# A change to a kernel

A Trainium2 kernel in Tile. Each change is traced through the code before it is run; then its result is given, and at the end why.

## The inputs

From the reference program:

~~~python
D_MODEL = 1024
BATCH = 1
SEQ = 256
DEPTH = 2
N_MIXERS = 2
N_ATTN_LAYERS = (DEPTH + 1) // 2
N_SSM_LAYERS = DEPTH // 2
D_FF = 2816
ATTN_HEADS = 16
ATTN_HEAD_DIM = 64
KV_RANK = 256
IDX_HEADS = 8
IDX_HEAD_DIM = 64
TOPK_MAX = 256
Q_BLOCK = 128
ATTN_Q_DIM = ATTN_HEADS * ATTN_HEAD_DIM
ATTN_IN = ATTN_Q_DIM + KV_RANK + IDX_HEADS * IDX_HEAD_DIM + IDX_HEAD_DIM + IDX_HEADS
SSM_INNER = 2 * D_MODEL
SSM_HEAD_DIM = 64
SSM_HEADS = SSM_INNER // SSM_HEAD_DIM
SSM_GROUPS = 4
SSM_STATE = 128
SSM_CONV = 4
SSM_CHUNK = 128
SSM_CONV_DIM = SSM_INNER + 2 * SSM_GROUPS * SSM_STATE
SSM_IN = SSM_INNER + SSM_CONV_DIM + SSM_HEADS
DEEPNORM_ALPHA = (2.0 * DEPTH) ** 0.25
DEEPNORM_BETA = (8.0 * DEPTH) ** -0.25
LN_EPS = 1e-5
RMS_EPS = 1e-6
kernel_name = 'hybrid_dsa_ssd_macaron_deepnorm'
~~~

The reference program's inputs, by name, type and shape:

~~~text
x: float32 [1, 256, 1024]
ln_g: float32 [2, 3, 1024]
ln_b: float32 [2, 3, 1024]
ffn1_w_in: float32 [2, 1024, 5632]
ffn1_w_out: float32 [2, 2816, 1024]
ffn2_w_in: float32 [2, 1024, 5632]
ffn2_w_out: float32 [2, 2816, 1024]
attn_w_in: float32 [1, 1024, 1864]
attn_kv_norm: float32 [1, 256]
attn_w_uk: float32 [1, 16, 64, 256]
attn_w_uv: float32 [1, 16, 256, 64]
attn_w_out: float32 [1, 1024, 1024]
ssm_w_in: float32 [1, 1024, 5152]
ssm_conv_w: float32 [1, 4, 3072]
ssm_conv_b: float32 [1, 3072]
ssm_dt_bias: float32 [1, 32]
ssm_a_log: float32 [1, 32]
ssm_d: float32 [1, 32]
ssm_norm_g: float32 [1, 2048]
ssm_w_out: float32 [1, 2048, 1024]
~~~

## The kernel

This version passes the check below. Parts that the changes do not touch are left out, as marked.

~~~python
from contextlib import ExitStack
import numpy as np
import concourse.bass as bass
import concourse.tile as tile
from concourse import mybir
from concourse._compat import with_exitstack
from concourse.masks import make_identity
F32 = mybir.dt.float32
F32R = mybir.dt.float32r
AF = mybir.ActivationFunctionType
ALU = mybir.AluOpType
AX = mybir.AxisListType
D = 1024
SEQ = 256
DEPTH = 2
DK = D // 128
FF = 2816
NJ = FF // 128
HEADS = 16
HD = 64
KVR = 256
IH = 8
TOPK = 64
INNER = 2048
SH = 32
SG = 4
ALPHA = (2.0 * DEPTH) ** 0.25
LN_EPS = 1e-5
RMS_EPS = 1e-6
MASKED = -1e30
TAKEN = -3e38
OQ, OC, OQI, OKI, OWI = 0, 1024, 1280, 1792, 1856
OZ, OXS, OB, OCC, ODT = 0, 2048, 4096, 4608, 5120
NA_ATTN = KVR + IH + HD
class Plan:
    def __init__(self):
        self.raws, self.forms = [], []
    def raw(self, a):
        self.raws.append(a)
        return len(self.raws) - 1
    def form(self, r):
        self.forms.append((r, None, False))
        return r
    def append(self, a):
        return self.form(self.raw(a))
    def sum(self, r, other, dma=False):
        self.forms.append((r, other, dma))
WIDE = 2
LAG = 6
FIRST = (8, 12, 16)
SEVEN = (4, 8, 12, 16)
MOST = 2500
def ffn_steps(seven):
    steps, j, o = [], 2 * WIDE, 0
    while j < NJ:
        kind, n = ('S', 4) if j in seven else ('R', 1)
        j += n
        outs = list(range(o, min(o + 4, max(o, j - LAG))))
        o += len(outs)
        steps.append((kind, j - n, outs))
    assert o == NJ - LAG, o
    return steps
def ffn_units(ws, wi, wo, wide, lag, seven, last=True):
    def colblk(c0):
        return wi[:, c0:c0 + 128]
    def ktile(blk):
        n = blk.shape[1]
        return blk.reshape(DK, 128, n).transpose(1, 0, 2)
    def out_unit(j):
        ws.append(wo[j * 128:(j + 1) * 128])
# ... lines 71 to 76 left out
    def quarter(j, kh):
        blk = np.concatenate([wi[:, j * 128:(j + 2) * 128], wi[:, FF + j * 128:FF + (j + 2) * 128]], axis=1)
        t = ktile(blk)
        return [t[:, k:k + 2].reshape(128, -1) for k in (4 * kh, 4 * kh + 2)]
    for kind, j, outs in ffn_steps(seven):
        if kind == 'S':
            few = len(outs) < 4
            outs = [None] * (4 - len(outs)) + outs
            def out():
                o = outs.pop(0)
                if o is not None:
                    out_unit(o)
            b11 = [ws.append(a) for a in quarter(j, 0)]
            b12 = [ws.raw(a) for a in quarter(j + 2, 0)]
            for i in range(2):
                ws.sum(b11[i], b12[i])
            out()
            b22 = [ws.raw(a) for a in quarter(j + 2, 1)]
            if not few:
                for r in b22:
# ... lines 97 to 103 left out
            for i in range(2):
                ws.sum(b12[i], b22[i], True)
            b21 = [ws.append(a) for a in quarter(j, 1)]
            out()
# ... lines 108 to 117 left out
def a_units(ws, blk, per):
    t = blk.reshape(DK, 128, -1).transpose(1, 0, 2)
    for k in range(0, DK, per):
        n = min(per, DK - k)
        ws.append(t[:, k:k + n].reshape(128, -1))
def b_units(ws, wi, c0, n):
    for c in range(c0, c0 + n * 128, 128):
        ws.append(wi[:, c:c + 128].reshape(DK, 128, 128).transpose(1, 0, 2).reshape(128, -1))
# ... lines 126 to 139 left out
    def zcol(g):
        return wi[:, OZ + g * 512:OZ + (g + 1) * 512]
    def out(g, k0, k1):
        for k in range(4 * g + k0, 4 * g + k1):
            ws.append(wo[k * 128:(k + 1) * 128])
    def xs(g, i0, i1):
        b_units(ws, wi, OXS + g * 512 + i0 * 128, i1 - i0)
# ... lines 147 to 160 left out
WARM = 3
FILL = 2
def all_units(v):
    ws = Plan()
    ffn_units(ws, v['ffn1_w_in'][0], v['ffn1_w_out'][0], WIDE, LAG, FIRST)
    attn_units(ws, v['attn_w_in'][0], v['attn_w_uk'][0], v['attn_w_uv'][0], v['attn_w_out'][0])
    ffn_units(ws, v['ffn2_w_in'][0], v['ffn2_w_out'][0], WIDE, LAG, SEVEN, False)
    ffn_units(ws, v['ffn1_w_in'][1], v['ffn1_w_out'][1], WIDE, LAG, SEVEN, False)
    ssd_units(ws, v['ssm_w_in'][0], v['ssm_w_out'][0])
    ffn_units(ws, v['ffn2_w_in'][1], v['ffn2_w_out'][1], WIDE, LAG, SEVEN, False)
    return ws
class Weights:
    def __init__(self, nc, raw_tile, split_pool, src, widths, forms, slots, raws):
        self.nc, self.raw_tile, self.sp, self.src = nc, raw_tile, split_pool, src
        self.widths, self.forms, self.slots, self.raws = widths, forms, slots, raws
        self.offs = np.concatenate([[0], np.cumsum(np.array(widths) * 128)]).tolist()
        self.n, self.nraw = len(forms), len(widths)
        self.loaded = self.summed = self.made = self.done = self.dead = self.debt = 0
        self.defer = False
        self.scale = {}
        self.raw, self.hl, self.late = {}, {}, []
        self.uses = {}
        self.added, self.prior = set(), {}
        self.adds = [u for u, f in enumerate(forms) if f[2]]
        last = {}
        for u, f in enumerate(forms):
            self.prior[u] = last.get(f[0], (-1, None))
            last[f[0]] = (u, u)
            if f[1] is not None:
                last[f[1]] = (last.get(f[1], (-1, None))[0], u)
            for r in f[:2]:
                if r is not None:
                    self.uses[r] = self.uses.get(r, 0) + 1
    def parts(self, u):
        w = self.widths[self.forms[u][0]]
        return [(0, w // 2), (w // 2, w // 2)] if u == 0 else [(0, w)]
    def load(self):
        r = self.loaded
        w = self.widths[r]
        t = self.raw_tile("raw")
        for c, n in self.parts(0) if r == 0 else [(0, w)]:
            self.nc.sync.dma_start(t[:, c:c + n], bass.AP(tensor=self.src.tensor, offset=self.offs[r] + c,
                                                          ap=[[w, 128], [1, n]]))
        self.raw[r] = t
        self.loaded += 1
    def used(self, r):
        self.uses[r] -= 1
        if not self.uses[r]:
            self.raw.pop(r)
            self.dead += 1
    def owe(self, cols):
        self.debt += cols
    def product(self):
        self.debt = max(self.debt - 2400, 0)
    def add(self, u):
        r, other, _ = self.forms[u]
        self.nc.gpsimd.dma_start(self.raw[r], self.raw[other], accum_op=ALU.add)
        self.used(other)
        self.added.add(u)
        self.adds.remove(u)
    def early(self):
        for u in self.adds[:8]:
            r, other, _ = self.forms[u]
            form, use = self.prior[u]
            if max(r, other) < self.loaded and max(form, -1) < self.made and form not in self.late \
                    and (use is None or use < self.summed):
                self.add(u)
    def sum(self):
        u = self.summed
# ... lines 230 to 232 left out
        if other is not None and u not in self.added:
# ... lines 234 to 236 left out
            if dma:
                self.add(u)
            else:
                self.nc.vector.tensor_add(self.raw[r], self.raw[r], self.raw[other])
                self.owe(self.widths[r])
                self.used(other)
        self.summed += 1
    def sums(self, ahead=2):
        self.early()
        while self.summed < min(self.n, self.made + ahead):
            u = self.summed
            form = self.prior[u][0]
            if self.forms[u][1] is not None and u not in self.added and (form >= self.made or form in self.late):
                return
            self.sum()
        self.early()
    def make(self, between=None):
        nc, u = self.nc, self.made
        r = self.forms[u][0]
        if self.summed <= u:
            self.sum()
        raw = self.raw[r]
        w = self.widths[r]
        h = self.sp.tile([128, 1024], F32R, name=f"wh{u}", tag="wh", bufs=self.slots)
        lo = self.sp.tile([128, 1024], F32R, name=f"wl{u}", tag="wl", bufs=self.slots)
        for c, n in self.parts(u):
            if u in self.scale:
                nc.scalar.activation(h[:, c:c + n], raw[:, c:c + n], AF.Copy, scale=self.scale[u])
            else:
                nc.scalar.copy(h[:, c:c + n], raw[:, c:c + n])
            if between:
                nc.vector.tensor_sub(lo[:, c:c + n], raw[:, c:c + n], h[:, c:c + n].bitcast(F32))
                if not c:
                    between()
        if between:
            self.used(r)
        else:
            self.late.append(u)
        self.hl[u] = (h, lo)
        self.made += 1
        self.owe(w)
    def lows(self, keep=0):
        while len(self.late) > max(keep, 0):
            u = self.late.pop(0)
            h, lo = self.hl[u]
            r = self.forms[u][0]
            raw = self.raw[r]
            for c, n in self.parts(u):
                s = slice(c, c + n)
                if u in self.scale:
                    self.nc.vector.scalar_tensor_tensor(lo[:, s], raw[:, s], self.scale[u], h[:, s].bitcast(F32),
                                                        op0=ALU.mult, op1=ALU.subtract)
                else:
                    self.nc.vector.tensor_sub(lo[:, s], raw[:, s], h[:, s].bitcast(F32))
            self.used(r)
        self.prefetch()
    def prefetch(self):
        while self.loaded < self.nraw and self.loaded < self.dead + self.raws:
            self.load()
    def highs(self, n=1):
        while n and self.made < self.n and self.made < self.done + self.slots:
            self.make()
            n -= 1
    def pump(self, n=1, now=False, most=None):
        now = now or not self.defer
        if not now:
            self.lows()
        while n and self.made < self.n and self.made < self.done + self.slots:
            if most is not None and self.debt > most and self.made > self.done + 5:
                break
            self.make()
            n -= 1
        if now:
            self.lows()
        else:
            self.sums()
    def get(self, u):
        while self.made <= u:
            assert self.made < self.done + self.slots, (u, self.done)
            self.make()
        if u in self.late:
            self.lows(len(self.late) - 1 - self.late.index(u))
        return self.hl[u]
    def retire(self, upto):
        for u in [u for u in self.hl if u < upto]:
            self.free(u)
    def free(self, u):
        self.hl.pop(u)
        self.done += 1
def head_banks(n, per, base=0):
    return [[base + b + p + 2 * i for i in range(per)] for b in range(0, n, 2 * per) for p in range(2)]
def bcast_rows(ap, off, n):
    return bass.AP(tensor=ap.tensor, offset=ap.offset + off, ap=[[0, 128], [1, n]])
@with_exitstack
def trunk_kernel(ctx: ExitStack, tc: tile.TileContext, widths, forms, x, ln_g, ln_b, wts, kvg, convp,
                 dt_bias, a_log, d_skip, norm_g, out):
    nc = tc.nc
    SLOTS, RAWS = 10, 4
    consts = ctx.enter_context(tc.tile_pool(name="consts", bufs=1))
    ring = ctx.enter_context(tc.tile_pool(name="ring", bufs=1))
    wk = ctx.enter_context(tc.tile_pool(name="wk", bufs=1))
    dram = ctx.enter_context(tc.tile_pool(name="dram", bufs=1, space=bass.MemoryType.DRAM))
    psum = ctx.enter_context(tc.tile_pool(name="psum", bufs=1, space=bass.MemoryType.PSUM))
    ctx.enter_context(tc.manual_schedule())
    cnt = [0]
    def nm(s):
        cnt[0] += 1
        return f"{s}_{cnt[0]}"
    def f4(s):
        return wk.tile([128, 1024], F32, name=nm(s), tag="f4", bufs=12)
    def f2(s):
        return wk.tile([128, 512], F32, name=nm(s), tag="f2", bufs=9)
    def f1(s):
        return wk.tile([128, 256], F32, name=nm(s), tag="f1", bufs=6)
    def r2(s):
        return wk.tile([128, 512], F32R, name=nm(s), tag="r2", bufs=10)
    def tiny(s, n=32):
        return wk.tile([128, n], F32, name=nm(s), tag=f"tiny{n}", bufs=14 if n == 32 else 4)
    def consts_w(s):
        return wk.tile([128, 64], F32, name=nm(s), tag="sp" + s, bufs=1)
    def pmm():
        return psum.tile([128, 512], F32, name=nm("pmm"), tag="pmm", bufs=2)
    spare = [0]
    def pspare(n):
        spare[0] = (spare[0] + 1) % (n + 2)
        if spare[0] < 2:
            return pmm()
        a, b = divmod(spare[0] - 2, 2)
        return psum.tile([128, 512], F32, name=nm("psp"), tag=f"acc{a}{b}", bufs=1)
    def ptr():
        return psum.tile([128, 512], F32, name=nm("ptr"), tag="ptr", bufs=2)
    W = Weights(nc, f4, ring, wts, widths, forms, SLOTS, RAWS)
    xs_ = [consts.tile([128, D], F32, name=f"x{t}") for t in range(2)]
    def load_x(eng, t, hf):
        c = slice(hf * 512, (hf + 1) * 512)
        eng.dma_start(xs_[t][:, c], x[0, t * 128:(t + 1) * 128, c])
# ... lines 373 to 380 left out
    half = consts.tile([128, 1], F32, name="half")
    nc.vector.memset(half, 0.5)
    nc.scalar.activation(half, half, AF.Silu)
    ident = consts.tile([128, 128], F32, name="ident")
    make_identity(nc, ident)
    warm = ptr()
    def warm_up(n):
        for i in range(n):
            nc.tensor.transpose(warm[:, (i % 4) * 128:(i % 4 + 1) * 128], ident, ident)
    warm_up(10)
    tri = consts.tile([128, 128], F32, name="tri")
    nc.gpsimd.memset(tri, 1.0)
    nc.gpsimd.affine_select(tri, tri, pattern=[[1, 128]], compare_op=ALU.is_ge, fill=0.0,
                            base=0, channel_multiplier=-1)
    after = consts.tile([128, 128], F32, name="after")
    nc.gpsimd.memset(after, 1.0)
    nc.gpsimd.affine_select(after, after, pattern=[[-1, 128]], compare_op=ALU.is_gt, fill=0.0,
                            base=0, channel_multiplier=1)
    cbias = consts.tile([128, 128], F32, name="cbias")
    nc.gpsimd.memset(cbias, 0.0)
    nc.gpsimd.affine_select(cbias, cbias, pattern=[[-1, 128]], compare_op=ALU.is_ge, fill=MASKED,
                            base=0, channel_multiplier=1)
    mhalf = consts.tile([128, 1], F32, name="mhalf")
    nc.gpsimd.memset(mhalf, -0.5)
    kvg_sb = consts.tile([128, 2], F32, name="kvg_sb")
    nc.gpsimd.dma_start(kvg_sb, kvg)
    convp_sb = consts.tile([128, 5, 24], F32, name="convp_sb")
    nc.gpsimd.dma_start(convp_sb, convp)
    dtb = consts.tile([128, SH], F32, name="dtb")
    nc.gpsimd.dma_start(dtb, bcast_rows(dt_bias, 0, SH))
    al = consts.tile([128, SH], F32, name="al")
    nc.gpsimd.dma_start(al, bcast_rows(a_log, 0, SH))
    ng_sb = consts.tile([128, 16], F32, name="ng_sb")
    nc.gpsimd.dma_start(ng_sb, norm_g)
    dsk = consts.tile([128, SH], F32, name="dsk")
    nc.gpsimd.dma_start(dsk, bcast_rows(d_skip, 0, SH))
    def rsqrt_pool(src, eps):
        n = src.shape[1]
        e = tiny("rse")
        nc.gpsimd.tensor_scalar(e[:, :n], src, float(eps), None, op0=ALU.add)
        o = tiny("rs")
        nc.gpsimd.tensor_tensor(o[:, :n], e[:, :n], mhalf.to_broadcast([128, n]) if n > 1 else mhalf, op=ALU.pow)
        return o[:, :n]
    def split_psum(H, L, ps):
        nc.scalar.copy(H, ps)
        nc.vector.tensor_sub(L, ps, H.bitcast(F32))
    def mm3(ps, lh, ll, rh, rl, first, last, on=False):
        nc.tensor.matmul(ps, lh, rh, start=first, stop=False, skip_group_check=on)
        nc.tensor.matmul(ps, lh, rl, start=False, stop=False, skip_group_check=on)
        nc.tensor.matmul(ps, ll, rh, start=False, stop=last, skip_group_check=on)
    class XT:
        def __init__(self, ff=False):
            self.ff, self.ps, self.forms = ff, {}, {}
            self.HL = wk.tile([128, DK, 2 * SEQ], F32R, name=nm("xT"), tag="xT", bufs=1)
            self.H, self.L = self.HL[:, :, :SEQ], self.HL[:, :, SEQ:]
        def fill(self, t, hfs=(0, 1)):
            for hf in hfs:
                if self.ff:
                    ps = self.ps[t, hf] = psum.tile([128, 512], F32, name=nm("pxT"), tag=f"acc{t}{hf}", bufs=1)
                else:
                    ps = ptr()
                for i in range(4):
                    k = 4 * hf + i
                    nc.tensor.transpose(ps[:, i * 128:(i + 1) * 128], xs_[t][:, k * 128:(k + 1) * 128], ident)
                sl = (slice(None), slice(4 * hf, 4 * hf + 4), slice(t * 128, (t + 1) * 128))
                split_psum(self.H[sl], self.L[sl], ps.rearrange("p (k t) -> p k t", k=4))
        def sums(self, i):
# ... lines 448 to 450 left out
            def high(name, o):
                self.forms[name] = [wk.tile([128, 512], F32R, name=nm("xf"), tag="f2", bufs=9) for _ in range(2)]
                nc.scalar.copy(self.forms[name][0], o)
            def low(name, o):
                nc.vector.tensor_sub(self.forms[name][1], o, self.forms[name][0].bitcast(F32))
            if i == 0:
                nc.scalar.copy(b, self.ps[1, 0])
            elif i == 1:
                nc.vector.tensor_sub(a, b, self.ps[1, 1])
                nc.vector.tensor_sub(b, self.ps[0, 0], b)
# ... lines 461 to 476 left out
        def side(self, name):
            if name in self.forms:
                H, L = self.forms[name]
                return lambda k: (H[:, k * 128:(k + 1) * 128], L[:, k * 128:(k + 1) * 128])
            t, c = int(name[1]) - 1, int(name[2]) - 1
            sl = slice(t * 128, (t + 1) * 128)
            return lambda k: (self.H[:, 4 * c + k, sl], self.L[:, 4 * c + k, sl])
    def load_ln(i):
        g, b = f4("lng"), f4("lnb")
        nc.gpsimd.dma_start(g, bcast_rows(ln_g, i * D, D))
        nc.gpsimd.dma_start(b, bcast_rows(ln_b, i * D, D))
        return g, b
    def layernorm(t, acc, c, gb, store=False, rest=None, mid=None, pre=None):
        g, b = gb
        st = tiny("st")
        x_ = xs_[t]
        def add(c0, c1, a):
            nc.vector.scalar_tensor_tensor(x_[:, c0:c1], a, c / ALPHA, x_[:, c0:c1], op0=ALU.mult, op1=ALU.add)
        w = D // 2 if rest is None else D // 4
# ... lines 496 to 510 left out
        def center(sl):
            nc.vector.scalar_tensor_tensor(x_[:, sl], x_[:, sl], mv[:, 0:1], g[:, sl],
                                           op0=ALU.subtract, op1=ALU.mult)
        def scale(sl):
            nc.vector.scalar_tensor_tensor(x_[:, sl], x_[:, sl], rstd, b[:, sl], op0=ALU.mult, op1=ALU.add)
            if store:
                nc.sync.dma_start(out[0, t * 128:(t + 1) * 128, sl], x_[:, sl])
# ... lines 518 to 526 left out
    def accs(only=None):
        return {t: [psum.tile([128, 512], F32, name=nm("acc"), tag=f"acc{t}{h}", bufs=1) for h in range(2)]
                for t in range(2) if only in (None, t)}
    def proj_a(ps, xT, t, u0, n, per, retire, k0=0, k1=DK):
        for k in range(k0, k1):
            H, L = W.get(u0 + k // per)
            c = (k % per) * n
            sl = slice(t * 128, (t + 1) * 128)
            mm3(ps, xT.H[:, k, sl], xT.L[:, k, sl], H[:, c:c + n], L[:, c:c + n], k == 0, k == DK - 1)
            if retire and (k % per == per - 1 or k == DK - 1):
                W.retire(u0 + k // per + 1)
    def proj_b(ps, xT, u, retire=True):
        H, L = W.get(u)
        for k in range(DK):
            c = slice(k * 128, (k + 1) * 128)
            mm3(ps, H[:, c], L[:, c], xT.H[:, k, :], xT.L[:, k, :], k == 0, k == DK - 1)
        if retire:
            W.retire(u + 1)
    def proj_w(ps, xT, u):
        H, L = W.get(u)
        for k in range(DK):
            nc.tensor.matmul(ps, H[:, k * 128:(k + 1) * 128], xT.HL[:, k, :], start=k == 0, stop=False)
        for k in range(DK):
            nc.tensor.matmul(ps[:, :SEQ], L[:, k * 128:(k + 1) * 128], xT.H[:, k, :], start=False, stop=k == DK - 1)
        W.retire(u + 1)
    def out_k(acc, t, lh, ll, u, first, last):
        H, L = W.get(u)
        for hf in range(2):
            c = slice(hf * 512, (hf + 1) * 512)
            mm3(acc[t][hf], lh, ll, H[:, c], L[:, c], first, last)
    def tail(acc, c, gb, ks, u, lhs, first, last, hook=None, early=0, ff=False):
# ... lines 558 to 564 left out
        for t in range(2):
            for s, (i, hf) in enumerate(order[t]):
# ... lines 567 to 571 left out
                H, L = W.get(u + i)
# ... lines 573 to 583 left out
            if t and last:
                rest = pmm()[:, :256]
                for q, ps in enumerate((acc[t][1][:, :256], rest)):
                    ws = slice(512 + q * 256, 768 + q * 256)
                    for i, k in enumerate(ks):
                        H, L = W.get(u + i)
# ... lines 590 to 597 left out
    def ffn(xT, u0, ln_i, first=False, last=False, ff=False, seven_at=SEVEN):
        W.raws = 7
        W.defer = False
        W.debt = 0
# ... lines 602 to 606 left out
        def later(f, d=1):
            while len(queue) < d:
                queue.append([])
            queue[d - 1].append(f)
        def items():
            for f in queue.pop(0) if queue else []:
                f()
        def step(n=2):
            items()
            W.pump(n, most=MOST)
        ready = {}
        def tr(w):
            pt = psum.tile([128, 512], F32, name=nm("pht"), tag=f"acc1{w}", bufs=1) if w < WIDE else ptr()
            for t in range(2):
                h = ready.pop((t, w))
                for i in range(2):
                    nc.tensor.transpose(pt[:, i * 256 + t * 128:i * 256 + (t + 1) * 128], h[:, i * 128:(i + 1) * 128],
                                        ident)
            nc.scalar.copy(hH[w], pt)
            return lambda: nc.vector.tensor_sub(hL[w], pt, hH[w].bitcast(F32))
        def glu(t, w, c, sil=None):
            g, h = (c[:, :256], c[:, 256:]) if sil is None else (sil, f1("h"))
            nc.scalar.activation(g, c[:, :256], AF.Silu)
            def mul():
                nc.vector.tensor_mul(h, c[:, 256:], g)
                W.owe(800)
                ready[t, w] = h
                if (1 - t, w) in ready:
                    later(lambda: later(tr(w)), 5 - 2 * w if w < WIDE and not first else 2)
            later(mul)
        def wide(t, w, ps, k0, k1):
            proj_a(ps, xT, t, u + 4 * w, 512, 2, t == 1, k0, k1)
# ... lines 639 to 687 left out
        W.defer = True
        u += 4 * WIDE
        acc = {}
        def lhs(j, t):
            s = slice((j % 2) * 256 + t * 128, (j % 2) * 256 + (t + 1) * 128)
            return hH[j // 2][:, s], hL[j // 2][:, s]
        def out_pieces(jjs):
            nonlocal u
            for jj in jjs:
                if not acc:
                    acc.update(accs())
                for t in range(2):
                    out_k(acc, t, *lhs(jj, t), u, jj == 0, False)
                W.product()
                u += 1
                W.retire(u)
                step()
        def product(ps, name, first):
            nonlocal u
            side = xT.side(name)
            for k in range(4):
                H, L = W.get(u + k // 2)
                c = slice((k % 2) * 512, (k % 2 + 1) * 512)
                mm3(ps, *side(k), H[:, c], L[:, c], first and not k, k == 3, not first)
            u += 2
            W.product()
            W.retire(u)
        def one(j):
# ... lines 716 to 719 left out
            H, L = [a[j // 2][:, (j % 2) * 256:(j % 2 + 1) * 256] for a in (hH, hL)]
            g, h = f1("gate"), f1("h")
            def half(o):
                nonlocal u
                ps = bank()
                proj_w(ps, xT, u)
                W.product()
                u += 1
                nc.scalar.copy(o, ps[:, SEQ:])
                return lambda: nc.vector.tensor_add(o, ps[:, :SEQ], o)
            def mul():
                nc.vector.tensor_mul(h, h, g)
                W.owe(1400)
                later(lambda: nc.scalar.copy(H, h))
                later(lambda: nc.vector.tensor_sub(L, h, H.bitcast(F32)), 2)
# ... lines 735 to 740 left out
        def seven(j, outs):
            few = len(outs) < 4
            outs = [None] * (4 - len(outs)) + outs
            def out():
                o = outs.pop(0)
                if o is not None:
                    out_pieces([o])
# ... lines 748 to 750 left out
            X, Y, Z = pmm(), ptr() if few else pmm(), None
            c1, c2 = f4("c1"), f4("c2")
            p1, u2, u3, y5 = c1[:, :512], c1[:, 512:], c2[:, :512], c2[:, 512:]
            def c12():
                nc.vector.tensor_sub(u2, Y, u2)
                W.owe(600)
                later(lambda: glu(0, w + 1, u2))
            def c22():
                nc.vector.tensor_sub(y5, y5, u3)
                W.owe(600)
                later(lambda: glu(1, w + 1, y5))
            def c11():
                nc.vector.tensor_add(p1, Z, p1)
                W.owe(600)
                later(lambda: glu(0, w, p1))
# ... lines 766 to 789 left out
            Z = ptr()
# ... lines 791 to 809 left out
    def attention(xT, u, ln_i):
# ... lines 811 to 813 left out
        lt, ki, qs, ss = {}, {}, {}, {}
        uq = u + 3
        def latent(t):
            ps = pmm()
            proj_a(ps[:, :NA_ATTN], xT, t, u, NA_ATTN, 3, t == 1)
            lt[t] = f2("lt")
            nc.scalar.copy(lt[t][:, :NA_ATTN], ps[:, :NA_ATTN])
            sq = f1("sq")
            ss[t] = tiny("ss")
            nc.scalar.activation(sq, lt[t][:, :KVR], AF.Square, accum_out=ss[t][:, 0:1])
        def latent_norm(t):
            nc.vector.tensor_scalar(ss[t][:, 1:2], ss[t][:, 0:1], 1.0 / KVR, None, op0=ALU.mult)
            rc = rsqrt_pool(ss[t][:, 1:2], RMS_EPS)
            ki[t] = f1("ki")
            nc.vector.tensor_copy(ki[t][:, :128].rearrange("p (a d) -> p a d", a=2),
                                  lt[t][:, KVR + IH:NA_ATTN][:, None, :].to_broadcast([128, 2, HD]))
            wi = lt[t][:, KVR:KVR + IH]
            nc.vector.tensor_scalar(wi, wi, IH ** -0.5, None, op0=ALU.mult)
            nc.vector.tensor_scalar(lt[t][:, :KVR], lt[t][:, :KVR], rc, None, op0=ALU.mult)
        def qi_wide(t, k0, k1, ps):
            proj_a(ps, xT, t, uq, 512, 2, t == 1, k0, k1)
            if k1 == DK:
                qs[t] = f2("qs")
                nc.scalar.copy(qs[t], ps)
# ... lines 838 to 852 left out
        def qi_tr(t):
            pt = ptr()
            for i in range(4):
                nc.tensor.transpose(pt[:, i * 128:(i + 1) * 128], qs[t][:, i * 128:(i + 1) * 128], ident)
            nc.scalar.copy(qiT.rearrange("p (k t) -> p k t", k=4)[:, :, t * 128:(t + 1) * 128],
                           pt.rearrange("p (k t) -> p k t", k=4))
# ... lines 859 to 866 left out
        W.raws = 4
        W.defer = True
# ... lines 869 to 911 left out
        def topk(t, r0, r1):
            nk = 128 * (t + 1)
            sc = score[t]
            for r in range(r0, r1):
                m8 = tiny("m8")
                nc.vector.max(out=m8[:, :8], in_=sc[:, :nk])
                nc.vector.match_replace(out=sc[:, :nk], in_to_replace=m8[:, :8], in_values=sc[:, :nk],
                                        imm_value=TAKEN)
            if r1 == TOPK // 8:
                m = mb[t] = f1("mb")
                nc.vector.tensor_scalar(m[:, :nk], sc[:, :nk], -2e38, MASKED, op0=ALU.is_gt, op1=ALU.mult)
                nc.vector.tensor_add(m[:, nk - 128:nk], m[:, nk - 128:nk], cbias)
# ... lines 924 to 927 left out
        def q_tile(i):
            ps = pspare(2)
            uu = u + i if i < 4 else u + 4 + i
            proj_b(ps[:, :256], xT, uu, False)
            nc.scalar.copy(qv[i // 4][:, i % 4, :], ps[:, :256])
            W.free(uu)
            W.pump(2 if i < 4 else 1)
        def k_pair(m2):
            ps = pspare(2)
            for i in range(2):
                m = 2 * m2 + i
                for r in range(2):
                    H, L = W.get(uk + r)
                    c = slice(m * 128, (m + 1) * 128)
                    rs = slice(r * 256, (r + 1) * 256)
                    mm3(ps[:, i * 256:(i + 1) * 256], H[:, c], L[:, c], cT[0][:, rs], cT[1][:, rs], r == 0, r == 1)
            nc.scalar.copy(kT[m2 // 2][:, (m2 % 2) * 512:(m2 % 2 + 1) * 512], ps)
        def v_half(t, hf):
            ps = pspare(2)
            c = slice(hf * 512, (hf + 1) * 512)
            for r in range(2):
                H, L = W.get(uv + r)
                s = slice(r * 256 + t * 128, r * 256 + (t + 1) * 128)
                mm3(ps, cT[0][:, s], cT[1][:, s], H[:, c], L[:, c], r == 0, r == 1)
            nc.scalar.copy(v[t][:, c], ps)
        sums = [tiny("sums") for _ in range(2)]
        rsum = [tiny("rsum") for _ in range(2)]
        oT, po, lgs, pTs = {}, {}, {}, {}
        def pair_heads(t, hf, b):
            return head_banks(8, 512 // (128 * (t + 1)), 8 * hf)[2 * b:2 * b + 2]
        def logits(t, hf, b, now=True):
            hss = pair_heads(t, hf, b)
            nk, per = 128 * (t + 1), len(hss[0])
# ... lines 961 to 981 left out
        def exps(t, hs, lg, mx):
            nk = 128 * (t + 1)
            for i, h in enumerate(hs):
                c = slice(i * nk, (i + 1) * nk)
                nc.scalar.activation(lg[:, c], lg[:, c], AF.Exp, bias=mx[:, h:h + 1], scale=-1.0,
                                     accum_out=sums[t][:, h:h + 1])
        def normalise(t, hf, b):
            hss = pair_heads(t, hf, b)
            nk = 128 * (t + 1)
            s = slice(hss[0][0], hss[1][-1] + 1)
            nc.vector.reciprocal(rsum[t][:, s], sums[t][:, s])
            for q in range(2):
                for i, h in enumerate(hss[q]):
                    c = slice(i * nk, (i + 1) * nk)
                    nc.vector.tensor_scalar(lgs[t, hf, b][q][:, c], lgs[t, hf, b][q][:, c], rsum[t][:, h:h + 1], None,
                                            op0=ALU.mult)
        def p_tr(t, hf, b):
            pTs[t, hf, b] = []
            for lg in lgs.pop((t, hf, b)):
                pt = ptr()
                for i in range(4):
                    nc.tensor.transpose(pt[:, i * 128:(i + 1) * 128], lg[:, i * 128:(i + 1) * 128], ident)
                pT = f2("pT")
                nc.scalar.copy(pT, pt)
                pTs[t, hf, b].append(pT)
        def pv(t, hf, b):
            hss = pair_heads(t, hf, b)
            if not b:
                po[t, hf] = psum.tile([128, 512], F32, name=nm("po"), tag=f"acc1{hf}", bufs=1)
            pT = pTs.pop((t, hf, b))
            for i in range(len(hss[0])):
                for kt in range(t + 1):
                    for q in range(2):
                        h = hss[q][i]
                        p0, j = (h % 2) * 64, h % 8 // 2
                        nc.tensor.matmul(po[t, hf][p0:p0 + 64, j * 128:(j + 1) * 128], v[kt][:, h * 64:(h + 1) * 64],
                                         pT[q][:, (i * (t + 1) + kt) * 128:(i * (t + 1) + kt + 1) * 128],
                                         start=kt == 0, stop=kt == t)
        def o_split(t, hf):
            oT[t, hf] = (r2("oH"), r2("oL"))
            split_psum(*oT[t, hf], po[t, hf])
        def lhs(k, t):
            s = slice((k % 4) * 128, (k % 4 + 1) * 128)
            H, L = oT[t, k // 4]
            return H[:, s], L[:, s]
        def out_part(k, hf, t):
            if not acc:
                acc.update(accs(0))
            H, L = W.get(uo + k)
            cs = slice(hf * 512, (hf + 1) * 512)
            mm3(acc[t][hf], *lhs(k, t), H[:, cs], L[:, cs], k == 0, k == 7)
        def out_both(k, t):
            for hf in range(2):
                out_part(k, hf, t)
# ... lines 1036 to 1104 left out
        W.raws = 7
# ... lines 1106 to 1112 left out
        acc[1] = [psum.tile([128, 512], F32, name=nm("acc"), tag="acc10", bufs=1)]
# ... lines 1114 to 1119 left out
        acc[1].append(psum.tile([128, 512], F32, name=nm("acc"), tag="acc11", bufs=1))
# ... lines 1121 to 1125 left out
        for hf in range(2):
            for k in range(4, 8):
                if hf and k == 4:
                    nxt = XT(True)
                    nxt.fill(0)
                    W.lows()
# ... lines 1132 to 1138 left out
    def ssd(xT, u, ln_i):
# ... lines 1140 to 1143 left out
        scr = dram.tile([2, SH, 128], F32, name="scr")
        p = nc.gpsimd
        ab, r, rr, s = (consts_w(n) for n in ("ab", "r", "rr", "s"))
        e = ab
        def soft_a():
            for t in range(2):
                v = dtr[:, t * 32:(t + 1) * 32]
                p.tensor_add(v, v, dtb)
            p.tensor_scalar(ab, dtr, 0.0, None, op0=ALU.min)
            p.tensor_scalar(dt, dtr, 0.0, None, op0=ALU.max)
            p.tensor_sub(ab, ab, dt)
        def soft_b():
            nc.scalar.activation(e, ab, AF.Exp)
            nc.scalar.activation(abc, al, AF.Exp)
            p.tensor_scalar(r, e, 2.0, None, op0=ALU.add)
            nc.vector.reciprocal(r, r)
            p.tensor_mul(r, r, e)
            p.tensor_mul(rr, r, r)
            p.tensor_scalar(s, rr, 2.0 / 15, 2.0 / 13, op0=ALU.mult, op1=ALU.add)
            for d in (11, 9, 7, 5, 3, 1):
                p.tensor_mul(s, s, rr)
                p.tensor_scalar(s, s, 2.0 / d, None, op0=ALU.add)
            p.tensor_mul(s, s, r)
            p.tensor_add(dt, dt, s)
# ... lines 1168 to 1172 left out
        def cumsums():
            pt = ptr()
            for t in range(2):
                v = adt[:, t * 32:(t + 1) * 32]
                nc.tensor.matmul(pt[:, t * 32:(t + 1) * 32], tri, v, start=True, stop=True)
                nc.tensor.matmul(pt[:32, 128 + t * 128:256 + t * 128], v, tri, start=True, stop=True)
            nc.tensor.matmul(pt[:, 64:96], after, adt[:, :32], start=True, stop=True)
            nc.scalar.activation(dend, pt[:, 64:96], AF.Exp)
            nc.scalar.activation(eacs, pt[:, 32:64], AF.Exp)
            at = f1("at")
            nc.vector.tensor_copy(at[:32], pt[:32, 128:384])
            nc.gpsimd.dma_start(scr.rearrange("t h l -> h t l"), at[:32].rearrange("p (t l) -> p t l", t=2))
            for t in range(2):
                acs[t] = tiny("acs")
                nc.vector.tensor_copy(acs[t], pt[:, t * 32:(t + 1) * 32])
        W.raws = 4
        W.defer = True
        first_out = u + 10 + 8 + 4 + 16 + 1
        for k in range(16):
            W.scale[first_out + (2 * k if k < 4 else 3 + k)] = ng_sb[:, k:k + 1]
        spare[0] = 0
        def z0(t, c):
            if not t and not c:
                zs[0] = f4("zs")
            ps = pspare(4)
            proj_a(ps[:, :272], xT, t, u + 3 * c, 272, 3, False)
            if t:
                for i in range(3):
                    W.free(u + 3 * c + i)
            if c == 0:
                nc.scalar.copy(dtr[:, t * 32:(t + 1) * 32], ps[:, :32])
                return lambda: nc.scalar.activation(zs[0][:, t * 512:t * 512 + 240], ps[:, 32:272], AF.Silu)
            return lambda: nc.scalar.activation(zs[0][:, t * 512 + 240:t * 512 + 512], ps[:, :272], AF.Silu)
        zps, turn = {}, [0]
        def xbank():
            turn[0] += 1
            return psum.tile([128, 512], F32, name=nm("pxs"), tag=("acc00", "acc01", "acc10")[turn[0] % 3], bufs=1)
        def z_half(g, t, i, uu):
            if not i:
                zps[t] = ptr() if t and g == 1 else pmm()
            ps = zps[t]
            for k in range(4 * i, 4 * i + 4):
                H, L = W.get(uu + k // 2)
# ... lines 1216 to 1225 left out
        def decay_load(t, g):
            M[t, g] = f4("M")
            nc.gpsimd.dma_start(M[t, g], scr[t:t + 1, g * 8:(g + 1) * 8, :].rearrange("o h l -> o (h l)")
                                .to_broadcast([128, 1024]))
        bT, cTt = f4("bT"), f4("cTt")
        late = []
        def flush():
            while late:
                nc.scalar.activation(*late.pop(0), AF.Silu)
        def conv(ps, i, out_t):
            w = convp_sb
            a = f1("cv")
            nc.scalar.activation(a, ps[:, :256], AF.Identity, bias=w[:, 4, i:i + 1], scale=w[:, 3, i:i + 1])
            flush()
            for s in range(1, 4):
                nc.vector.scalar_tensor_tensor(a[:, s:], ps[:, :256 - s], w[:, 3 - s, i:i + 1], a[:, s:],
                                               op0=ALU.mult, op1=ALU.add)
            late.append((out_t, a))
        def bc_tile(i):
            ps = xbank()
            proj_b(ps[:, :256], xT, u + 10 + i, False)
            W.free(u + 10 + i)
            dst = bT if i < 4 else cTt
            conv(ps, 16 + i, dst[:, (i % 4) * 256:(i % 4 + 1) * 256])
            W.pump(1 + i % 2)
        cbm = f4("cbm")
        btok = f2("btok")
        def b_tr():
            pt = pspare(4)
            for g in range(SG):
                nc.tensor.transpose(pt[:, g * 128:(g + 1) * 128], bT[:, g * 256:g * 256 + 128], ident)
            nc.scalar.copy(btok, pt)
        def cb(t):
            pt = pspare(4)
            for g in range(SG):
                c = slice(g * 256 + t * 128, g * 256 + (t + 1) * 128)
                nc.tensor.matmul(pt[:, g * 128:(g + 1) * 128], bT[:, c], cTt[:, c], start=True, stop=True)
            nc.vector.tensor_mul(cbm[:, t * 512:(t + 1) * 512].rearrange("p (g l) -> p g l", g=SG),
                                 pt.rearrange("p (g l) -> p g l", g=SG),
                                 tri[:, None, :].to_broadcast([128, SG, 128]))
        acc = {}
        def hv(ap):
            return ap.rearrange("p (h d) -> p h d", h=8)
        def hb(ap, g):
            return ap[:, g * 8:(g + 1) * 8][:, :, None].to_broadcast([128, 8, 64])
        def decay_seg(t, g, on_act=False):
            m = M[t, g]
            for h in range(8):
                hs = slice(h * 128, (h + 1) * 128)
                a = acs[t][:, g * 8 + h:g * 8 + h + 1]
                if on_act:
                    nc.scalar.activation(m[:, hs], m[:, hs], AF.Relu, bias=a, scale=-1.0)
                else:
                    nc.vector.tensor_scalar(m[:, hs], m[:, hs], a, 0.0, op0=ALU.subtract, op1=ALU.min)
        def decay_exp(t, g, on_act=False):
            nc.scalar.activation(M[t, g], M[t, g], AF.Exp, scale=-1.0 if on_act else 1.0)
        def decay_cb(t, g):
            mv = M[t, g].rearrange("p (h l) -> p h l", h=8)
            nc.vector.tensor_mul(mv, mv, cbm[:, None, t * 512 + g * 128:t * 512 + (g + 1) * 128]
                                 .to_broadcast([128, 8, 128]))
        yT = {}
        y, xd, xe, st, ss = {}, {}, {}, {}, {}
        def x_tok(t, g):
            if t:
                pt = ptr()
            elif g < 3:
                pt = psum.tile([128, 512], F32, name=nm("pxt"), tag="acc11", bufs=1)
            else:
                pt = pmm()
            for i in range(4):
                nc.tensor.transpose(pt[:, i * 128:(i + 1) * 128], xsT[g][i][:, t * 128:(t + 1) * 128], ident)
            y[t], xd[t] = f2("xdt"), f2("xtok")
            nc.vector.tensor_mul(hv(y[t]), hv(pt), hb(dt[:, t * 32:(t + 1) * 32], g))
            nc.vector.tensor_mul(hv(xd[t]), hv(pt), hb(dsk, g))
        def x_end(g):
            xe[g] = f2("xe")
            nc.vector.tensor_mul(hv(xe[g]), hv(y[0]), hb(dend, g))
        def diag(t, g):
            m = M.pop((t, g))
            py = ptr()
            for h in range(8):
                nc.tensor.matmul(py[:, h * 64:(h + 1) * 64], m[:, h * 128:(h + 1) * 128],
                                 y[t][:, h * 64:(h + 1) * 64], start=True, stop=True)
            return py
        def state(g):
            pst = ptr()
            nc.tensor.matmul(pst, btok[:, g * 128:(g + 1) * 128], xe[g], start=True, stop=True)
            st[g] = f2("st")
            nc.scalar.copy(st[g], pst)
        def carry(g):
            po = ptr()
            nc.tensor.matmul(po, cTt[:, g * 256 + 128:g * 256 + 256], st[g], start=True, stop=True)
            nc.vector.tensor_mul(hv(xe[g]), hv(po), hb(eacs, g))
            nc.vector.tensor_add(xd[1], xd[1], xe[g])
        def gate(t, g, py):
            nc.vector.tensor_add(y[t], py, xd[t])
            nc.vector.tensor_mul(y[t], y[t], zs[g][:, t * 512:(t + 1) * 512])
        def square(t):
            ss[t] = tiny("ss")
            nc.scalar.activation(xd[t], y[t], AF.Square, accum_out=ss[t][:, 0:1])
        def root(t):
            nc.vector.tensor_scalar(ss[t][:, 1:2], ss[t][:, 0:1], 1.0 / 512, None, op0=ALU.mult)
            ss[t] = rsqrt_pool(ss[t][:, 1:2], RMS_EPS)
        def norm(t):
            nc.scalar.activation(y[t], y[t], AF.Copy, scale=ss[t])
        def y_tr(t, g):
            pt = ptr()
            for i in range(4):
                nc.tensor.transpose(pt[:, i * 128:(i + 1) * 128], y[t][:, i * 128:(i + 1) * 128], ident)
            yT[g, t] = (r2("yH"), r2("yL"))
            split_psum(*yT[g, t], pt)
        def xs_tile(g, i, uu):
            if not i:
                xsT[g] = []
            ps = xbank() if g < 3 else pmm()
            proj_b(ps[:, :256], xT, uu, False)
            W.free(uu)
            o = wk.tile([128, 256], F32, name=nm("xsT"), tag="xsT", bufs=5)
            conv(ps, g * 4 + i, o)
            xsT[g].append(o)
            W.pump(1)
        def out_piece(k, uu):
            if not acc:
                acc.update(accs())
            for t in range(2):
                H, L = yT[k // 4, t]
                s = slice(k % 4 * 128, (k % 4 + 1) * 128)
                out_k(acc, t, H[:, s], L[:, s], uu, k == 0, False)
            W.free(uu)
            W.pump(1)
# ... lines 1356 to 1372 left out
        W.pump(2)
        uz = u + 6
        for i in range(8):
            bc_tile(i)
            if i == 5:
                cumsums()
                for t in range(2):
                    decay_load(t, 0)
        u += 18
        for i in range(4):
            xs_tile(0, i, u + i)
            if i == 0:
                b_tr()
                cb(0)
                cb(1)
        decay_seg(0, 0)
        z_half(1, 1, 1, uz)
        flush()
        x_tok(0, 0)
        x_tok(1, 0)
        decay_seg(1, 0)
        decay_exp(0, 0)
        decay_exp(1, 0)
        W.lows()
        u += 4
        py = {}
        for g in range(SG):
            if g < 2:
                f = [lambda i=i: xs_tile(g + 1, i, u + i) for i in range(4)]
                f += [lambda t=t, i=i: (z_half(g + 2, t, i, u + 4), W.pump(1)) for t in range(2) for i in range(2)]
            elif g == 2:
                x3 = [lambda i=i: xs_tile(3, i, u + 2 * i) for i in range(4)]
                o0 = [lambda i=i: out_piece(i, u + 2 * i + 1) for i in range(4)]
                f = [x3[0], x3[1], o0[0], x3[2], o0[1], x3[3], o0[2], o0[3]]
            else:
                f = [lambda i=i: out_piece(4 + i, u + i) for i in range(6)]
            f[0]()
            if g:
                x_tok(0, g)
                x_tok(1, g)
            else:
                decay_cb(0, 0)
                decay_cb(1, 0)
            x_end(g)
            f[1]()
            f[2]()
            py[0] = diag(0, g)
            state(g)
            gate(0, g, py[0])
            if g < 3:
                decay_load(0, g + 1)
            f[3]()
            carry(g)
            square(0)
            root(0)
            py[1] = diag(1, g)
            gate(1, g, py[1])
            if g < 3:
                decay_load(1, g + 1)
            f[4]()
# ... lines 1433 to 1453 left out
        def late_y():
            y_tr(1, 3)
        def lhs(k, t):
            H, L = yT[k // 4, t]
            s = slice(k % 4 * 128, (k % 4 + 1) * 128)
            return H[:, s], L[:, s]
        gb = load_ln(ln_i)
        return u + 6, tail(acc, 1.0, gb, list(range(10, 16)), u, lhs, False, False, late_y, ff=True)
    xT = XT(True)
    u, xT = ffn(xT, 0, 0, first=True, seven_at=FIRST)
    u, xT = attention(xT, u, 1)
    u, xT = ffn(xT, u, 2, ff=True)
    u, xT = ffn(xT, u, 3)
    u, xT = ssd(xT, u, 4)
    u, _ = ffn(xT, u, 5, last=True)
    assert u == W.n, (u, W.n)
_ARGS = ['x', 'ln_g', 'ln_b', 'wts', 'kvg', 'convp', 'dt_bias', 'a_log', 'd_skip', 'norm_g']
def kernel(**inputs):
# ... lines 1472 to 1488 left out
    for name in _ARGS:
        a = np.ascontiguousarray(host[name])
        arrays[f"in_{name}_dram"] = a
        args.append(nc.dram_tensor(f"in_{name}_dram", a.shape, _mybir.dt.from_np(a.dtype),
                                   kind="ExternalInput").ap())
    args.append(nc.dram_tensor("out_0_dram", (1, SEQ, D), _mybir.dt.from_np(np.dtype('float32')),
# ... lines 1495 to 1500 left out
~~~

## The check

Each version is built for the chip and then run in the instruction-level simulator with its race detector on. The run must end, and the outputs must be finite and agree with the reference within bounds. A version can fail by a data race, a semaphore race, a deadlock, NaN or inf, wrong values, a read of memory that it has not written, or a refusal by the build. The simulator fills memory that was never written with NaN and refuses most reads of bytes that still belong to an earlier tile. Tile gives a tile its slot at its first write; tiles of one tag take their slots in the order in which the code first writes them, while other ready work may be reordered; a deadlock over slots is found when the kernel is built.

## Change 1, to the kernel above

~~~diff
--- before.py
+++ after.py
@@ -178,6 +178,7 @@
         self.loaded = self.summed = self.made = self.done = self.dead = self.debt = 0
         self.defer = False
         self.scale = {}
+        self.by_dma = set()
         self.raw, self.hl, self.late = {}, {}, []
         self.uses = {}
         self.added, self.prior = set(), {}
@@ -268,7 +269,11 @@
                 nc.vector.tensor_sub(lo[:, c:c + n], raw[:, c:c + n], h[:, c:c + n].bitcast(F32))
                 if not c:
                     between()
-        if between:
+        if u in self.by_dma:
+            nc.scalar.mul(lo, h.bitcast(F32), -1.0)
+            nc.gpsimd.dma_start(lo.bitcast(F32), raw, accum_op=ALU.add)
+            self.used(r)
+        elif between:
             self.used(r)
         else:
             self.late.append(u)
@@ -1190,6 +1195,8 @@
         first_out = u + 10 + 8 + 4 + 16 + 1
         for k in range(16):
             W.scale[first_out + (2 * k if k < 4 else 3 + k)] = ng_sb[:, k:k + 1]
+        first_x = u + 10 + 8 + 4
+        W.by_dma = {first_x + i for i in (1, 4, 6, 9, 12, 14)}
         spare[0] = 0
         def z0(t, c):
             if not t and not c:
@@ -1249,12 +1256,13 @@
             conv(ps, 16 + i, dst[:, (i % 4) * 256:(i % 4 + 1) * 256])
             W.pump(1 + i % 2)
         cbm = f4("cbm")
-        btok = f2("btok")
-        def b_tr():
+        cbx = f2("cbx")
+        def cb_cross():
             pt = pspare(4)
             for g in range(SG):
-                nc.tensor.transpose(pt[:, g * 128:(g + 1) * 128], bT[:, g * 256:g * 256 + 128], ident)
-            nc.scalar.copy(btok, pt)
+                nc.tensor.matmul(pt[:, g * 128:(g + 1) * 128], bT[:, g * 256:g * 256 + 128],
+                                 cTt[:, g * 256 + 128:g * 256 + 256], start=True, stop=True)
+            nc.scalar.copy(cbx, pt)
         def cb(t):
             pt = pspare(4)
             for g in range(SG):
@@ -1284,7 +1292,7 @@
             nc.vector.tensor_mul(mv, mv, cbm[:, None, t * 512 + g * 128:t * 512 + (g + 1) * 128]
                                  .to_broadcast([128, 8, 128]))
         yT = {}
-        y, xd, xe, st, ss = {}, {}, {}, {}, {}
+        y, xd, xe, ss = {}, {}, {}, {}
         def x_tok(t, g):
             if t:
                 pt = ptr()
@@ -1307,14 +1315,9 @@
                 nc.tensor.matmul(py[:, h * 64:(h + 1) * 64], m[:, h * 128:(h + 1) * 128],
                                  y[t][:, h * 64:(h + 1) * 64], start=True, stop=True)
             return py
-        def state(g):
-            pst = ptr()
-            nc.tensor.matmul(pst, btok[:, g * 128:(g + 1) * 128], xe[g], start=True, stop=True)
-            st[g] = f2("st")
-            nc.scalar.copy(st[g], pst)
         def carry(g):
-            po = ptr()
-            nc.tensor.matmul(po, cTt[:, g * 256 + 128:g * 256 + 256], st[g], start=True, stop=True)
+            po = psum.tile([128, 512], F32, name=nm("po"), tag="acc11", bufs=1) if g < 2 else pmm()
+            nc.tensor.matmul(po, cbx[:, g * 128:(g + 1) * 128], xe[g], start=True, stop=True)
             nc.vector.tensor_mul(hv(xe[g]), hv(po), hb(eacs, g))
             nc.vector.tensor_add(xd[1], xd[1], xe[g])
         def gate(t, g, py):
@@ -1382,7 +1385,7 @@
         for i in range(4):
             xs_tile(0, i, u + i)
             if i == 0:
-                b_tr()
+                cb_cross()
                 cb(0)
                 cb(1)
         decay_seg(0, 0)
@@ -1417,7 +1420,6 @@
             f[1]()
             f[2]()
             py[0] = diag(0, g)
-            state(g)
             gate(0, g, py[0])
             if g < 3:
                 decay_load(0, g + 1)
~~~

### Trace

1. The hunks in order.
- `Weights.__init__`: adds the empty set `by_dma`.
- `make`: for units in `by_dma`, ScalarE writes -h into `lo` (tag `wl`, F32R, [128,1024]); a GpSimd DMA accumulates `raw` (tag `f4`) into `lo.bitcast(F32)`; `used(r)` follows at once and the unit skips `late`.
- `ssd`: `first_x = u + 22`, `by_dma` = offsets 1, 4, 6, 9, 12, 14.
- `btok`/`b_tr` become `cbx`/`cb_cross`: tag `f2`, PSUM from `pspare(4)`, matmuls in place of transposes.
- The dict `st` is removed.
- `state` is removed; `carry` takes `acc11` for g<2, `pmm` otherwise, and multiplies `cbx` by `xe[g]`.
- The call site swaps `b_tr()` for `cb_cross()`.
- The call `state(g)` is removed.

2. Is the carry algebra preserved? Matmul computes lhsT.T @ rhs. Old: `btok[s,n]` = B0, so st[n,p] = Σ_s B0[s,n]·xe[s,p], then po[l,p] = Σ_n cTt[n,128+l]·st[n,p]. New: `cbx[s,l]` = Σ_n bT[n,s]·cTt[n,128+l] with bT columns g*256..+128 (chunk 0) and cTt columns g*256+128..+256 (chunk 1); po[l,p] = Σ_s cbx[s,l]·xe[s,p]. These are the same double sum. For g=3 the slices are 768:896 and 896:1024, in bounds. No causal mask is needed across chunks.

3. Is `cTt` written before `cb_cross` reads it? `conv` defers the Silu through `late`. `bc_tile(7)` leaves cTt[:,768:1024] pending; `xs_tile(0, 0, u)` calls `conv`, whose `flush()` issues it before `cb_cross()` is traced. The four matmuls each use `start=True, stop=True` on disjoint columns of one bank. The Trainium skill, "PSUM — Partial Sum Buffer", states that a first matmul clears bits and leaves data, so earlier blocks survive until `nc.scalar.copy(cbx, pt)`. The `pspare(4)` call count is unchanged.

4. Can `acc11` in `carry` deadlock? It has bufs=1. Sequence: `x_tok(0,0)` pt, read by its two `tensor_mul` lines; carry(0) po, read only by `tensor_mul(hv(xe[g]), hv(po), ...)`; `x_tok(0,1)`; carry(1); `x_tok(0,2)`; then `accs()`. In g=0 and g=1 the fillers are `xs_tile` (xbank: acc00, acc01, acc10) and `z_half`; `accs()` first runs at `o0[0]` = f[2] of g=2, after the last `acc11` carry. Every earlier holder's readers are traced before the next write. Lines 1433 to 1453 and part of `z_half` are left out.

5. `pmm` for g≥2, bufs=2. g=2: f[0], f[1] use xbank? `xs_tile(3,i)` has `g < 3` false, so `pmm()`. Each such ps is read inside `conv` before the function returns. f[3] = x3[2] takes one slot, carry takes the other and reads it immediately. g=3: `x_tok(0,3)` takes `pmm`, read at once; carry follows. No printed holder spans a carry. `ptr` loses two tiles per group and `f2` loses `st`, so pressure falls.

6. Which units does `by_dma` name, with u the entry value? Layout from the printed code: z0 uses u..u+5, `uz = u + 6` to u+9, bc tiles u+10..17, xs group 0 u+18..21. The loop starts at u+22 = `first_x`. `first_out = u + 39`, and g=2 uses `u + 2 * i + 1` for `o0`, so g=2 starts at u+38: eight units each for g=0 and g=1. In each, offsets 0..3 are xs tiles and 4..7 are z units. Offsets 1, 4, 6 give an xs unit and two z units in g=0; 9, 12, 14 the same in g=1. The highest, u+36, is below u+39, so none has a `scale`, and lo = raw − h is the right formula.

7. Are the widths right? `nc.scalar.mul(lo, h...)` reads all 1024 columns of `h`. An xs unit from `b_units` is DK×128 = 1024 wide. `z_half` reads `uu + k // 2`, two k-tiles of the 512 `zcol` columns, again 1024. `h` is fully written by `nc.scalar.copy(h[:, c:c + n], ...)` with parts [(0,1024)], and `raw` is an `f4` of 1024 columns, so DMA shapes match. `ssd_units` is partly left out.

8. Timing of the set: units u+23 onward cannot be made before `by_dma` is assigned, since `made < done + slots` with 10 slots bounds `made` near u+10 on entry.

9. Ordering. ScalarE writes h, then reads h and writes lo: a same-engine read after write on tracked tiles, ordered by Tile's dependencies. The DMA reads and writes lo after that write, and the matmuls in `mm3` read `ll`/`L` after the DMA; Tile tracks these through the tile, including the bitcast view. `used(r)` pops the raw and raises `dead`; the next `load()` only asks for an `f4` slot, released after the DMA as an accessor. `f4` occupancy does not exceed `raws` counted raws plus ones waiting on a DMA that depends on already traced work, so no cycle forms. The Trainium skill, "DMA: Bandwidth & Descriptors", warns that an accumulate needs no other access in flight; the dependencies above give that.

10. Legality of the DMA. Accumulate is allowed only from GpSimd; the line uses `nc.gpsimd`. Both sides are F32 after the bitcast, so no cast occurs. SBUF to SBUF, 128 partitions, each element named once.

11. Is the content of `lo` still a float32r operand? Every other writer of an F32R tile here writes it under the F32R type, and `bitcast(F32)` appears only on reads (`h[:, s].bitcast(F32)`). The split rests on the engine rounding on such a write: `nc.scalar.copy(h, raw)` rounds, and `lo` carries the remainder. The Trainium skill, "DMA: Bandwidth & Descriptors", states that a float32r destination always casts, so the format is distinct from float32. Here the last writer of `lo` is a DMA through an F32 view, which skips the cast. −h is exact, and raw − h is exact in fp32. `mm3` then consumes `L` as F32R: for `proj_b`, `matmul(ps, ll, rh, ...)` on unit u+23.

12. Consequence. Numerically the unrounded remainder is harmless: any truncation is of second order. The open question is whether the build accepts a float32r matmul operand whose producer wrote plain float32. The Trainium skill does not say. The printed code keeps strictly to rounded producers, and this is the one new access that departs from that.

13. Weighing. The carry rewrite is exact algebra with fp32 matmuls, slots close in steps 4 and 5, indices and widths close in steps 6 and 7, and ordering closes in step 9. The remaining place is the F32-view DMA into `lo`. No printed rule forbids it; the engine, dtype match and shapes are legal, and the values are right. A refusal is possible but does not follow from the printed lines. The riskiest new access is that DMA; `nc.scalar.mul(lo, h.bitcast(F32), -1.0)` writes all of `lo` first, and the bitcast makes the transfer cast-free. The version is expected to pass, with a build refusal the main risk.

Verdict before the run: it passes the check (chance of passing: 60 in 100).

### Result

The version passed the check. It also gave the right result on a Trainium2 chip.

## Why change 1 passed

A near version deadlocked:

~~~text
DeadlockException: Deadlock detected!
Tile po_946_7855 (needed by I-7856, InstMatmult from kernel.py::1320) is waiting for a slot of tag 'acc11' of pool 'psum' (bufs=1); all of that tag's slots are held by acc_938_7785.
If the tiles on a line above must be live at the same time, raise bufs= for their tag or give some of them another tag.
  line 1498, in kernel: with _tile.TileContext(nc) as tc:
~~~

From that version to this one:

~~~diff
--- before.py
+++ after.py
@@ -1317,5 +1317,5 @@
             return py
         def carry(g):
-            po = psum.tile([128, 512], F32, name=nm("po"), tag="acc11", bufs=1) if g < 3 else pmm()
+            po = psum.tile([128, 512], F32, name=nm("po"), tag="acc11", bufs=1) if g < 2 else pmm()
             nc.tensor.matmul(po, cbx[:, g * 128:(g + 1) * 128], xe[g], start=True, stop=True)
             nc.vector.tensor_mul(hv(xe[g]), hv(po), hb(eacs, g))
~~~

The tightest place is the PSUM tag `acc11` in the rewritten `carry`. The tag has `bufs=1` and is shared with `accs()`, whose tiles stay live through the whole output projection. The rule comes from the code and the message: a `bufs=1` tag cannot serve a new tile while its holder's release lies after that tile.

`accs()` first runs in `out_piece` under `if not acc`. For g=0 and g=1 the fillers are `xs_tile` and `z_half`, so `carry(0)` and `carry(1)` find the slot held only by an `x_tok` tile whose two `tensor_mul` readers are already traced. For g=2, `f[2]()` is `o0[0]`, which writes the accumulator before `carry(2)`. The clause `if g < 2 else pmm()` sends that carry to `pmm`.

The near version had `g < 3`. The message says `po_946_7855` waits for `acc11`, held by `acc_938_7785`: the holder is the accumulator, and the waiting tile is the `po` of `carry(2)`, since line 1320 is the matmul in `carry` and g=2 is the only trip in which the two versions differ. The accumulator is released only after `tail`, which needs `yT` of group 2, which depends on `xd[1]` from that carry. The build found the cycle, so no program existed.

`x_tok` keeps `elif g < 3` safely because `x_tok(0, 2)` precedes `f[2]()`.

The DMA into `lo.bitcast(F32)` was accepted by the build, and the chip run gave the right result.

The trace in hindsight. Step 4 decided the slot risk: `accs()` first runs at `f[2]()` of g=2, after the last `acc11` carry. Step 9 counts only raws in the occupancy of `f4`, but the tag also holds `bT`, `cTt`, `cbm`, `zs` and the `M` tiles; the build found no deadlock there, so the conclusion stands. Step 13 named the DMA as the riskiest access; the near version points to `acc11`. The build and the chip run settle the float32r doubt of steps 11 and 12 for these inputs. Step 4 rested on left-out lines of `z_half`, `tail` and the end of the group loop; steps 6 and 7 on `ssd_units`; the rounding claim in step 11 was inferred from usage.

To carry over. When a change moves a short-lived PSUM tile onto a `bufs=1` tag that a long-lived accumulator also uses, find the loop trip and the call at which the accumulator is first written, and check that the last borrowed use comes before it.
